# A change to a kernel

A Trainium2 kernel in raw Bass. Each change is traced through the code before it is run; then its result is given, and at the end why.

## The inputs

From the reference program:

~~~python
D_MODEL = 1024
BATCH = 1
SEQ = 256
DEPTH = 1
DEC_BATCH = 1
DEC_SEQ = 1024
PAST_LEN = 128
MIX_WIDTH = D_MODEL
ATTN_WIDTH = MIX_WIDTH // 2
FOURIER_WIDTH = MIX_WIDTH - ATTN_WIDTH
N_ATTN_HEADS = 4
ATTN_HEAD_V = ATTN_WIDTH // N_ATTN_HEADS
ATTN_HEAD_QK = ATTN_HEAD_V // 2
N_FOURIER_GROUPS = 4
FOURIER_GROUP = FOURIER_WIDTH // N_FOURIER_GROUPS
IN_PROJ_WIDTH = 3 * ATTN_WIDTH + FOURIER_WIDTH
Q_BLOCK = 128
PEER_HEADS = 8
PEER_N_KEYS = 128
PEER_N_EXPERTS = PEER_N_KEYS * PEER_N_KEYS
PEER_QUERY_DIM = 128
PEER_HALF = PEER_QUERY_DIM // 2
PEER_TOPK = 16
TOKEN_BLOCK = 128
LN_EPS = 1e-5
RMS_EPS = 1e-5
DEEPNORM_ALPHA = (2 * DEPTH) ** 0.25
DEEPNORM_BETA = (8 * DEPTH) ** -0.25
kernel_name = 'hybrid_diffattn_fnet_peer_encoder'
_drawn_inputs = setup_inputs
def setup_inputs(seed: int = 0) -> dict:
    key = jax.random.key(seed)
    ks = jax.random.split(key, 24)
    f32 = jnp.float32
    def nrm(k, shape, scale):
        return jax.random.normal(k, shape, f32) * scale
    col_scale = jnp.concatenate([jnp.ones((2 * ATTN_WIDTH,), f32),
                                 jnp.full((ATTN_WIDTH + FOURIER_WIDTH,), DEEPNORM_BETA, f32)])
    return {
        'x_prompt': nrm(ks[0], (BATCH, SEQ, D_MODEL), 1.0),
        'x_sample': nrm(ks[1], (DEC_BATCH, DEC_SEQ, D_MODEL), 1.0),
        'ln_in_g': 1.0 + nrm(ks[2], (D_MODEL,), 0.02),
        'ln_in_b': nrm(ks[3], (D_MODEL,), 0.02),
        'w_in': nrm(ks[4], (DEPTH, D_MODEL, IN_PROJ_WIDTH), D_MODEL ** -0.5) * col_scale,
        'lambda_q1': nrm(ks[5], (DEPTH, ATTN_HEAD_QK), 0.1),
        'lambda_k1': nrm(ks[6], (DEPTH, ATTN_HEAD_QK), 0.1),
        'lambda_q2': nrm(ks[7], (DEPTH, ATTN_HEAD_QK), 0.1),
        'lambda_k2': nrm(ks[8], (DEPTH, ATTN_HEAD_QK), 0.1),
        'subln_g': 1.0 + nrm(ks[9], (DEPTH, ATTN_HEAD_V), 0.02),
        'w_fourier': nrm(ks[10], (DEPTH, N_FOURIER_GROUPS, FOURIER_GROUP, FOURIER_GROUP),
                         FOURIER_GROUP ** -0.5 * DEEPNORM_BETA),
        'b_fourier': nrm(ks[11], (DEPTH, N_FOURIER_GROUPS, FOURIER_GROUP), 0.02),
        'w_out': nrm(ks[12], (DEPTH, MIX_WIDTH, D_MODEL), MIX_WIDTH ** -0.5 * DEEPNORM_BETA),
        'ln1_g': 1.0 + nrm(ks[13], (DEPTH, D_MODEL), 0.02),
        'ln1_b': nrm(ks[14], (DEPTH, D_MODEL), 0.02),
        'peer_wq': nrm(ks[15], (DEPTH, D_MODEL, PEER_HEADS * PEER_QUERY_DIM), D_MODEL ** -0.5),
        'peer_subkeys': nrm(ks[16], (DEPTH, PEER_HEADS, 2, PEER_N_KEYS, PEER_HALF), PEER_HALF ** -0.5),
        'peer_u': nrm(ks[17], (DEPTH, PEER_N_EXPERTS, D_MODEL), D_MODEL ** -0.5),
        'peer_v': nrm(ks[18], (DEPTH, PEER_N_EXPERTS, D_MODEL), DEEPNORM_BETA),
        'ln2_g': 1.0 + nrm(ks[19], (DEPTH, D_MODEL), 0.02),
        'ln2_b': nrm(ks[20], (DEPTH, D_MODEL), 0.02),
    }
def setup_inputs(seed=0):
    import zlib
    import numpy as np
    out = dict(_drawn_inputs(seed))
    spreads = {}
    factors = {}
    for name, (base, spread) in spreads.items():
        noise = np.random.default_rng([zlib.crc32(name.encode()), seed]).standard_normal(out[name].shape)
        drawn = base * np.exp(spread * noise) if base else spread * noise
        out[name] = __import__('jax').numpy.asarray(drawn.astype(out[name].dtype))
    for name, factor in factors.items():
        out[name] = (out[name] * factor).astype(out[name].dtype)
    return out
~~~

## The kernel

This version passes the check below. Parts that the changes do not touch are left out, as marked.

~~~python
from collections import namedtuple
from contextlib import ExitStack
import numpy as np
import concourse.bass as bass
from concourse import mybir
F32 = mybir.dt.float32
U32 = mybir.dt.uint32
F32R = mybir.dt.float32r
BF16 = mybir.dt.bfloat16
ALU = mybir.AluOpType
ACT = mybir.ActivationFunctionType
AX = mybir.AxisListType
P = 128
D = 1024
DC = D // P
S_PROMPT, S_SAMPLE = 256, 1024
NT = (S_PROMPT + S_SAMPLE) // P
T = NT * P
H = 4
HF = 4
DQK = 64
PH = 8
NK = 128
TOPK = 16
NSLOT = PH * TOPK
EPS = 1e-5
ALPHA = 2.0 ** 0.25
LAMBDA_INIT = 0.8 - 0.6
OUT_SCALE = 1.0 - LAMBDA_INIT
SLOPES = [2.0 ** (-8.0 * (h + 1) / H) for h in range(H)]
BATCHES = [(0, S_PROMPT // P), (S_PROMPT // P, S_SAMPLE // P)]
NT_P = S_PROMPT // P
DIST_W = 2 * S_SAMPLE - P
RING = 8
NG_P, NG_S = 2, 3
NG = NG_P + NG_S
RING_P = 8
KEPT = 4
FILL_BEFORE, FILL_UNIT, FILL_HALF = 216, 2, 4
FILL_BESIDE = 28
ACTS_AT_UNIT = 20
FILL_TRUNK = FILL_BEFORE + FILL_UNIT * (32 - 2)
assert FILL_BEFORE + ACTS_AT_UNIT * FILL_UNIT == NG_P * 128
ND = NT - NG
TD = ND * P
HN = TD // 2
ROUND = 4
NR = NK // ROUND
WHOLE = 2
U_SLOTS = 3
AHEAD = [ROUND * q + ROUND - 1 for q in range(1, NR, 2)][-16:]
COMPUTED = [c for c in range(NK) if c not in AHEAD]
AHEAD_SLOTS, EXP_AHEAD, GAINS_AHEAD = 3, len(AHEAD) - 3, len(AHEAD) - 6
NH = 2
HELD = range(NG - NH, NG)
HALF_AT = [0, 6, 12, 17, 22, 27, 32]
PIECES, GATES_A, GATES_B = 35, 25, 34
PIECES_AT = [7] * 5 + [0] + [6] * 5 + [5]
HELD_AT = [0, 6]
RING_1 = 5
PHASE_2 = (NH - 1) * 2 * NSLOT
assert NR == HALF_AT[-1] and sum(PIECES_AT) == NH * PIECES and len(PIECES_AT) <= NR
GB_T = 4
NB = P // GB_T
SCORES_AT, LOAD_AT, EXP_AT = 16, 18, 26
ROWS = [(2, 3)] * (NT - NG)
LOOKED = [*range(NG, NT), NT_P]
SCORED = [*range(NT_P), *HELD, *LOOKED]
assert RING == RING_P and 2 * HN == TD and 2 * NSLOT % RING_P == 0
WIDE_A, NARROW_B = 4, 4
NCAND = WIDE_A * TOPK + (TOPK - WIDE_A) * NARROW_B
assert all(a < WIDE_A or b < NARROW_B for a in range(TOPK) for b in range(TOPK) if (a + 1) * (b + 1) <= TOPK)
NEG = -3.0e38
LAST = [*range(NT_P, NG), *(NG + t for t in (2, 3, 0, 1, 4))]
LAST_PARTS = [(0, 2), (2, 3), (3, 4), (4, 5), (5, 7), (7, 8)]
DVE_ORDER = ("p 1 1 1 1 1 1 g0 1 l0 1 1 1 u3 g1 v0 l1 1 1 v1 g2 v2 l2 v3 u4 1 1 g3 1 l3 1 u5 1 1 u6 1 1 "
             "n 1 1 m a0 1 1 1 a1 *")
Scratch = namedtuple("Scratch", "scur cand pick vals idf pabf iab eidf posu pshift pquot iu which")
def token_blocks():
    return [(a, min(a + 512, T)) for a in range(0, T, 512)]
QUERY_BLOCKS = [(a, a + 2) for a in range(0, NT, 2)]
def build(nc, x, ln_g, ln_b, w_in, lq1, lk1, lq2, lk2, subln_g, w_f, b_f, w_out, ln1_g, ln1_b,
          wq, skt, pu, ut, pv, ln2_g, ln2_b, dft_sample, dft_prompt, dft_chan, gates, kept, held, hidden, out):
    ctx = ExitStack()
    with ctx:
        origin = (nc.sbuf_base + 31) // 32 * 32
        def sb(name, at, cols, dt=F32):
            assert origin + 4 * (at + cols) <= nc.sbuf_usable_end
            return nc.alloc_sbuf_tensor_at(name, [P, cols], dt, offset=origin + 4 * at)
        def sem(name):
            return ctx.enter_context(nc.semaphore(name))
        BIG, XLN, QK, WB, GB, SM = 0, 20480, 30720, 40960, 49152, 51200
        big = sb("big", BIG, NT * 2 * D)
        xln = sb("xln", XLN, NT * D)
        qk = sb("qk", QK, DC * T)
        wbuf = sb("wbuf", WB, 8 * D)
        gb = sb("gb", GB, 2 * D)
        ident = sb("ident", SM, P)
        idx_sb = sb("idx_sb", SM + P, NG * P, U32)
        small = sb("small", SM + (NG + 1) * P, 1240)
        ah_sb, al_sb = sb("ah_sb", BIG, 4 * TD, F32R), sb("al_sb", BIG + 4 * TD, 4 * TD, F32R)
        peer_sb = sb("peer_sb", BIG + 8 * TD, 2 * D)
        x_at = BIG + 8 * D
        assert 8 * TD + 2 * D <= 8 * D
        xh_sb, xl_sb = sb("xh_sb", x_at, DC * TD, F32R), sb("xl_sb", x_at + DC * TD, DC * TD, F32R)
        assert x_at >= BIG + 8 * D and x_at + 2 * DC * TD <= XLN
        vh_sb, vl_sb = sb("vh_sb", QK, 4 * D, F32R), sb("vl_sb", QK + 4 * D, 4 * D, F32R)
        v_raw = sb("v_raw", QK + 4 * D, 4 * D)
# ... lines 109 to 115 left out
        look_sb = sb("look_sb", look_at, GB + 2 * D - NG_S * NSLOT - look_at)
        assert x_at + 2 * DC * TD <= BIG + 18 * D
        vf = big[:, DC * T:].rearrange("p (t n) -> p t n", t=NT)
        xn = xln[:, :].rearrange("p (t n) -> p t n", t=NT)
        xtb = [big[:, 0:2 * D].rearrange("p (c t) -> p c t", c=DC), big[:, 2 * D:10 * D].rearrange("p (c t) -> p c t", c=DC)]
        qkb = [qk[:, 0:2 * D].rearrange("p (c t) -> p c t", c=DC), qk[:, 2 * D:10 * D].rearrange("p (c t) -> p c t", c=DC)]
        w_vf_p = big[:, 12 * D:20 * D].rearrange("p (m c n) -> p m c n", m=2, c=DC)
        w_out_p = big[:, 2 * D:10 * D].rearrange("p (c n) -> p c n", c=DC)
        wq_p = big[:, 12 * D:20 * D].rearrange("p (m c n) -> p m c n", m=8, c=DC)
        w8 = wbuf[:, :].rearrange("p (m c n) -> p m c n", m=8, c=DC)
        w2 = wbuf[:, :].rearrange("p (m c n) -> p m c n", m=2, c=DC)
# ... lines 127 to 129 left out
        def early(cols):
            a = early_at[0]
            early_at[0] += cols
            assert early_at[0] <= 10 * D
            return qk[:, a:a + cols]
        def consts(flat):
            return (flat[:, 0:P], flat[:, P:2 * P], flat[:, 2 * P:2 * P + HF * P].rearrange("p (g e) -> p g e", g=HF),
                    flat[:, 6 * P:6 * P + HF])
# ... lines 138 to 155 left out
        def sm(cols):
            a = n_small[0]
            n_small[0] += cols
            assert n_small[0] <= 1240
            return small[:, a:a + cols]
# ... lines 161 to 182 left out
        def wk(cols):
            a = at[0]
            at[0] += cols
            assert at[0] <= 8 * D
            return big[:, 12 * D + a:12 * D + a + cols]
        late_at = [0]
        def lk(cols):
            a = late_at[0]
            late_at[0] += cols
            assert look_at + late_at[0] <= GB + 2 * D - NG_S * NSLOT
            return look_sb[:, a:a + cols]
# ... lines 194 to 211 left out
        iab = pre.iab
        hot = big[:, 10 * D:12 * D].rearrange("p (w b n) -> p w b n", w=2, b=8)
        slot_t = wk(3 * P).rearrange("p (w t) -> p w t", w=3)
        xq = wk(3 * NSLOT).bitcast(BF16).rearrange("p (q c s) -> p q c s", q=3, c=2)
# ... lines 216 to 221 left out
        pick32 = hot_flat[:, 3 * NK:3 * NK + 32]
        idx = idx_sb[:, 0:NG * P].rearrange("p (t s) -> p t s", t=NG)
        fixed_p = [big[:, 0:D], big[:, D:2 * D], qk[:, 0:D], qk[:, D:2 * D]]
        ring_trunk = fixed_p + [xn[:, NT - KEPT + k, :] for k in range(KEPT)]
        ring_late = fixed_p + [big[:, (16 + k) * D:(17 + k) * D] for k in range(KEPT)]
        assert len(ring_trunk) == len(ring_late) == RING_P
        def row_p(n):
            return (ring_trunk if n < FILL_TRUNK else ring_late)[n % RING_P]
        act_p, coef_p, gact_p, gates_p = (big[:, 10 * D + 2 * k * NSLOT:10 * D + 2 * (k + 1) * NSLOT]
                                          .rearrange("p (t s) -> p t s", t=NG_P) for k in range(4))
        sum_p = big[:, 11 * D:12 * D]
        spread = [wbuf[:, :].rearrange("p (j t) -> p j t", j=NK), big[:, 0:8 * D].rearrange("p (j t) -> p j t", j=NK)]
        xh = xh_sb[:, :].rearrange("p (c t) -> p c t", c=DC)
        xl = xl_sb[:, :].rearrange("p (c t) -> p c t", c=DC)
# ... lines 236 to 241 left out
        vr = v_raw[:, :].rearrange("p (e d) -> p e d", e=ROUND)
        g_in_two = [gate_sb[:, 0:TD], big[:, 8 * TD + 2 * D:9 * TD + 2 * D]]
        hid = [gate_sb[:, TD:2 * TD], gate_sb[:, 2 * TD:3 * TD]]
        act, coef, gact = (big[:, 9 * TD + 2 * D + k * NSLOT:9 * TD + 2 * D + (k + 1) * NSLOT] for k in range(3))
        assert 9 * TD + 2 * D + 3 * NSLOT <= 8 * D
        ring = [peer_sb[:, 0:D], xn[:, 0, :], xn[:, 1, :]] + [late_sb[:, k * D:(k + 1) * D] for k in range(5)]
        assert len(ring) == RING
        xcur = peer_sb[:, D:2 * D]
        gates_g = gb[:, 2 * D - NG_S * NSLOT:2 * D].rearrange("p (t s) -> p t s", t=NG_S)
        staged = [wbuf[:, a * D:(a + 2) * D] for a in (0, 2)]
        u_ahead = [wbuf[:, (4 + k) * D:(5 + k) * D].rearrange("p (c i) -> p c i", c=DC) for k in range(AHEAD_SLOTS)]
        x_ahead = xtb[1][:, :, (NG - NT_P) * P:]
        hid_ahead = [gb[:, D:D + TD], wbuf[:, 7 * D:7 * D + TD]]
        assert D + TD <= 2 * D - NG_S * NSLOT
        gains_p = (big[:, 0:D], big[:, D:2 * D])
        gains_s = (big[:, 18 * D:19 * D], big[:, 19 * D:20 * D])
        twin = [ctx.enter_context(nc.psum_tensor(f"twin{b}", [P, 1024], F32)) for b in range(4)]
        wide = twin[2:]
        acc = [twin[2], twin[3], twin[1], twin[0], twin[1]]
        assert len(acc) == ND
        act_psum = [t[:, :].rearrange("p (h n) -> p h n", h=2) for t in twin[:2]]
        def bank(n):
            return twin[n // 2][:, 512 * (n % 2):512 * (n % 2) + 512]
        def score_bank(t, c):
            return bank(4 * t + c if t < NT_P else (6 if t in (*HELD, *LOOKED[:2]) else 2) + c % 2)
        x_in = [sem(f"x_in{t}") for t in range(NT)]
        gain_in = [sem(f"gain_in{k}") for k in range(3)]
        block_in = [sem(f"block_in{m}") for m in range(8)]
# ... lines 270 to 308 left out
        xh_mm, xh_ev, xl_ev = sem("xh_mm"), sem("xh_ev"), sem("xl_ev")
        u_in = [sem(f"u_in{k}") for k in range(U_SLOTS)]
        v_in = [sem(f"v_in{e}") for e in range(ROUND)]
        ua_in = [sem(f"ua_in{k}") for k in range(AHEAD_SLOTS)]
        ahead_mm, ahead_ev, ahead_in = sem("ahead_mm"), sem("ahead_ev"), sem("ahead_in")
        ahead_out = [sem(f"ahead_out{k}") for k in range(2)]
        held_out, held_in = sem("held_out"), sem("held_in")
        g_in = [sem(f"g_in{e}") for e in range(2)]
        uh_done, ul_done = sem("uh_done"), sem("ul_done")
        vh_done, vl_done = sem("vh_done"), sem("vl_done")
        h_mm, hid_done = sem("h_mm"), sem("hid_done")
        gated, ah_done, al_done = sem("gated"), sem("ah_done"), sem("al_done")
        y_mm, y_add = sem("y_mm"), sem("y_add")
        started = sem("started")
        x_cur = sem("x_cur")
        wholes = sem("wholes")
        row_in_p = [sem(f"row_in_p{k}") for k in range(RING_P)]
        row_used_p = [sem(f"row_used_p{k}") for k in range(RING_P)]
        acts_p, gacts_p, coefs_p = sem("acts_p"), sem("gacts_p"), sem("coefs_p")
        merged_p = sem("merged_p")
        kept_out = sem("kept_out")
        acts, gacts, coefs = sem("acts"), sem("gacts"), sem("coefs")
        merged = sem("merged")
        row_in, row_used = row_in_p, row_used_p
        y_done, y_out = sem("y_done"), sem("y_out")
        block = ctx.enter_context(nc.Block())
        turns, spent = [], [2 * NG_P * NSLOT // RING_P] * RING
        for n in range(2 * NG_S * NSLOT):
            k = n % (RING_1 if n < PHASE_2 else RING)
            turns.append((k, spent[k]))
            spent[k] += 1
        NA = ND - WHOLE
        def nth(c):
            return sum(1 for k in COMPUTED if k < c)
        def place_of(t):
            return SCORED.index(t)
        def items_of(q):
            h = max(k for k in range(2 * NG_S) if HALF_AT[k] <= q)
            mine = range(HALF_AT[h], HALF_AT[h + 1])
            pieces = [PIECES_AT[r] if r < len(PIECES_AT) else 0 for r in range(NR)]
            total = NSLOT + sum(pieces[r] for r in mine)
            share = [(7, 6)[r % 2] if r < NR - 1 else 3 for r in mine]
            ends = [total * sum(share[:r + 1 - mine[0]]) // sum(share) - sum(pieces[mine[0]:r + 1]) for r in mine]
            first = ends[q - mine[0] - 1] if q > mine[0] else 0
            slots = [("slot", h * NSLOT + n) for n in range(first, ends[q - mine[0]])]
            looks = [("look", sum(pieces[:q]) + n) for n in range(pieces[q])]
            if q < HALF_AT[1] and HELD[0] == NT_P:
                return looks + slots
            both = sorted([((k + 0.5) / len(x), x[k]) for x in (slots, looks) for k in range(len(x))])
            return [what for _, what in both]
        def round_of(piece):
            return next(r for r in range(NR) if sum(PIECES_AT[:r + 1]) > piece)
        @block.sync
        def _(sp):
# ... lines 363 to 365 left out
            def load_consts(b):
                cc, scn, wf, bf = four_c[b]
                sp.dma_start(cc, dft_chan[0]).then_inc(four_in, 16)
                sp.dma_start(scn, dft_chan[1]).then_inc(four_in, 16)
                sp.dma_start(wf, w_f.rearrange("g c e -> c g e")).then_inc(four_in, 16)
                sp.dma_start(bf, b_f.rearrange("g e -> e g"), allow_slow_non_contiguous=True).then_inc(four_in, 16)
            def load_gains(k, g, b):
                sp.dma_start(g_row, g.partition_broadcast(P)).then_inc(gain_in[k], 16)
                sp.dma_start(b_row, b.partition_broadcast(P)).then_inc(gain_in[k], 16)
# ... lines 375 to 420 left out
            for k in range(RING_P - KEPT, RING_P):
                sp.wait_ge(row_used_p[k], len(range(k, FILL_TRUNK, RING_P)))
            sp.wait_ge(kept_out, 16 * KEPT)
            for k in range(KEPT):
# ... lines 425 to 429 left out
            sp.dma_start(skb[1], skt.rearrange("c d h n -> (c d) h n")).then_inc(sk_in, 16)
            sp.wait_ge(wq_mm, 8 * len(QUERY_BLOCKS))
            def load_ahead(k):
                if k >= AHEAD_SLOTS:
                    sp.wait_ge(ahead_mm, k - AHEAD_SLOTS + 1)
                sp.dma_start(u_ahead[k % AHEAD_SLOTS].rearrange("p c i -> p (c i)"), ut[AHEAD[k]])\
                    .then_inc(ua_in[k % AHEAD_SLOTS], 16)
            for k in range(AHEAD_SLOTS):
                load_ahead(k)
            for k, t in enumerate(HELD):
                sp.wait_ge(sc_ev, 4 * place_of(t) + 4)
                sp.dma_start(held[k], staged[k]).then_inc(held_out, 16)
            for k in range(len(AHEAD)):
                if k == GAINS_AHEAD:
                    sp.wait_ge(merged_p, NG_P)
                    for rows, v in zip(gains_p, (ln2_g, ln2_b)):
                        sp.dma_start(rows, v.partition_broadcast(P)).then_inc(gain_in[2], 16)
                if k + AHEAD_SLOTS < len(AHEAD):
                    load_ahead(k + AHEAD_SLOTS)
                sp.wait_ge(ahead_ev, k + 1)
                sp.dma_start(hidden[k], hid_ahead[k % 2]).then_inc(ahead_out[k % 2], 16)
# ... lines 451 to 456 left out
            def store_gates(i, m):
                sp.wait_ge(g_ev, i * NB + (NB // 2 * (m + 1) + 4))
                sp.dma_start(g_by_i[:, :, bass.ds(i * P + 64 * m, 64)], spread[m]).then_inc(g_out[m], 16)
# ... lines 460 to 464 left out
            def load_u(n):
                if n >= U_SLOTS:
                    sp.wait_ge(h_mm, n - U_SLOTS + 1)
                sp.dma_start(u_raw[n % U_SLOTS][:, :], ut[COMPUTED[n]]).then_inc(u_in[n % U_SLOTS], 16)
            def load_hidden(c):
                sp.wait_ge(al_done, c - 1)
                sp.dma_start(hid[c % 2], hidden[AHEAD.index(c)]).then_inc(ahead_in, 16)
            def load_gates(c):
                if c >= 2:
                    sp.wait_ge(gated, c - 1)
                sp.dma_start(g_in_two[c % 2], gates[c]).then_inc(g_in[c % 2], 16)
            def load_v(q, e):
                if q:
                    sp.wait_ge(y_mm, q * NA)
                sp.dma_start(vr[:, e, :], v_by_j[q * ROUND + e]).then_inc(v_in[e], 16)
            def load_held(k):
                if k:
                    sp.wait_ge(retrieved, NT - NH + k)
                sp.dma_start(look.scur.rearrange("p r n -> p (r n)"), held[k]).then_inc(held_in, 16)
            sp.wait_ge(g_out[0], 16 * (ND + 1))
            for k in range(2):
                sp.wait_ge(ahead_out[k], 8 * len(AHEAD))
            load_u(0)
            sp.wait_ge(sc_ev, 4 * NT)
            load_u(1)
            store_gates(ND - 1, 1)
# ... lines 491 to 499 left out
            for e in range(2, ROUND):
                load_v(0, e)
            for q in range(NR):
                for e in range(ROUND):
                    if q:
                        load_v(q, e)
                for k in range(ROUND):
                    c = q * ROUND + k
                    if c in COMPUTED and nth(c) + U_SLOTS < len(COMPUTED):
                        load_u(nth(c) + U_SLOTS)
                    if c + 2 < NK:
                        load_gates(c + 2)
                    if c + 2 in AHEAD:
                        load_hidden(c + 2)
                for n in range(1, NH):
                    if q == HELD_AT[n] - 1:
                        load_held(n)
            sp.wait_ge(h_mm, len(COMPUTED) - 1)
            for rows, v in zip(gains_s, (ln2_g, ln2_b)):
                sp.dma_start(rows, v.partition_broadcast(P)).then_inc(gain_in[2], 16)
            for n, t in enumerate(LAST):
                sp.wait_ge(y_done, NT_P + n + 1)
                sp.dma_start(out[t * P:(t + 1) * P, :], xn[:, t, :]).then_inc(y_out, 16)
            sp.wait_ge(y_out, 16 * NT)
        @block.gpsimd
        def _(pool):
            pool.memset(ident[:, :], 0.0).then_inc(const_done, 1)
            pool.wait_ge(const_done, 1)
            pool.affine_select(out=ident[:, :], in_=ident[:, :], compare_op=ALU.not_equal, fill=1.0, base=0,
                               pattern=[[-1, P]], channel_multiplier=1).then_inc(const_done, 1)
            def distances_of(b):
                pool.iota(distb[b], pattern=[[-1, dist_w[b]]], base=BATCHES[b][1] * P - P, channel_multiplier=1,
                          allow_small_or_imprecise_dtypes=True).then_inc(iota_done, 1)
            def options(which):
                pool.iota(which, pattern=[[1, TOPK], [0, PH]], base=0, channel_multiplier=0,
                          allow_small_or_imprecise_dtypes=True).then_inc(iota_done, 1)
# ... lines 536 to 540 left out
            for n in range(2 * NG_P * NSLOT):
                v, t, c = n // (NG_P * NSLOT), n // NSLOT % NG_P, n % NSLOT
                if n == FILL_BEFORE:
                    pool.wait_ge(dft_mm, 3 * 2 * HF)
                    distances_of(1)
                if v == 0 and c == 0:
                    pool.wait_ge(retrieved, t + 1)
                    pool.sem_inc(slots_free, 1)
# ... lines 549 to 567 left out
            pool.wait_ge(iota_done, 5)
            pool.wait_ge(wq_mm, 8 * len(QUERY_BLOCKS))
            made = [0]
            def then(ins):
                made[0] += 1
                ins.then_inc(tab_step, 1)
                pool.wait_ge(tab_step, made[0])
# ... lines 575 to 631 left out
        def att_groups(u, k):
            return sum((BATCHES[b][1] + 3) // 4 for _, b, _ in units[:u]) + k // 4
        @block.scalar
        def _(act_e):
            def evac(dst, src, func=ACT.Copy, **kw):
                return nc.scalar.activation(dst, src, func, **kw)
            def take_std(which, t0, t1):
                act_e.wait_ge(var_done, which + 1)
                nc.scalar.activation(std[:, t0:t1], veps[:, t0:t1], ACT.Sqrt).then_inc(std_done, 1)
            def take_xt(b):
                t0, nt = BATCHES[b]
                for n in range(2 * t0, 2 * (t0 + nt)):
                    t, half = divmod(n, 2)
                    act_e.wait_ge(xt_mm, n + 1)
                    evac(xtb[b][:, 4 * half:4 * half + 4, (t - t0) * P:(t - t0 + 1) * P],
                         bank(n % 8).rearrange("p (c t) -> p c t", c=4)).then_inc(xt_ev, 1)
            def take_qk(b, m, a, w, n):
                act_e.wait_ge(qk_mm, n + 1)
                evac(qkb[b][:, m, a:a + w], bank(n % 4)[:, 0:w], scale=DQK ** -0.5 if m < 4 else 1.0)\
                    .then_inc(qk_ev, 1)
# ... lines 652 to 731 left out
            def load_scores(t, turn):
                if t:
                    act_e.wait_ge(sc_used, turn)
                for c in range(4):
                    act_e.wait_ge(sc_mm, 4 * place_of(t) + c + 1)
                    last = evac(pre.scur.rearrange("p r n -> p (r n)")[:, 512 * c:512 * c + 512], score_bank(t, c))
                    last.then_inc(sc_ev, 1)
                act_e.wait_ge(sc_ev, 4 * place_of(t) + 4)
                act_e.sem_inc(sc_cur, 1)
            def hold_scores(t):
                for c in range(4):
                    act_e.wait_ge(sc_mm, 4 * place_of(t) + c + 1)
                    evac(staged[t - HELD[0]][:, 512 * c:512 * c + 512], score_bank(t, c)).then_inc(sc_ev, 1)
            def gate_exps(turn):
                act_e.wait_ge(best_sub, turn + 1)
                flat = best.rearrange("p h k -> p (h k)")
                nc.scalar.activation(flat, flat, ACT.Exp).then_inc(gate_exp, 1)
# ... lines 749 to 764 left out
            for n in range(8, 24):
# ... lines 766 to 769 left out
                if n == 8 + 5:
                    gate_exps(0)
            gate_exps(1)
            act_e.wait_ge(retrieved, NT_P)
            take_vf(1)
            take_fourier(1, [1, 2])
            attend(1)
            take_ot(1)
            take_std(3, NT_P, NT)
            act_e.wait_ge(wo_mm, 2 * NT)
            for k in range(1, len(QUERY_BLOCKS)):
                take_queries(k)
            for t in HELD:
                hold_scores(t)
            load_scores(LOOKED[0], NT_P)
            for k in range(len(AHEAD)):
                if k == EXP_AHEAD:
                    gate_exps(NT_P)
                act_e.wait_ge(ahead_mm, k + 1)
                if k >= 2:
                    act_e.wait_ge(ahead_out[k % 2], 16 * (k // 2))
                evac(hid_ahead[k % 2].rearrange("p (h t) -> p h t", h=2), act_psum[k % 2][:, :, 0:HN],
                     ACT.Gelu_apprx_tanh).then_inc(ahead_ev, 1)
            load_scores(LOOKED[1], NT_P + 1)
            take_std(4, 0, NT_P)
            for k in range(2):
                act_e.wait_ge(ahead_out[k], 8 * len(AHEAD))
            act_e.wait_ge(held_out, 16 * NH)
            act_e.wait_ge(y_done, NT_P)
            def hot_j_rows(i, b):
                act_e.wait_ge(dist_mm, i * NB + b + 1)
                act_e.wait_ge(g_mm, i * NB + b + 1)
                nc.scalar.activation(hot[:, 1, 4 * (b % 2):4 * (b % 2) + GB_T, :].rearrange("p k n -> p (k n)"),
                                     bank(4 + b % 2), ACT.Relu, bias=iota_row[:, 1:2], scale=-1.0).then_inc(hot_j, 1)
            def hot_i_rows(i, b):
                at = ROWS[i][1]
# ... lines 806 to 813 left out
            def store_bank(i, b):
                if b % (NB // 2) == 0:
                    act_e.wait_ge(g_out[b // (NB // 2)], i * 16 + 16)
                act_e.wait_ge(g_mm, i * NB + b + 3)
                t0 = GB_T * (b % (NB // 2))
                evac(spread[b // (NB // 2)][:, :, t0:t0 + GB_T],
                     bank(6 + b % 2).rearrange("p (t j) -> p j t", t=GB_T)).then_inc(g_ev, 1)
            def spread_tile(i, left):
# ... lines 822 to 828 left out
                for b in range(NB + 2):
                    if left > 1 and b == LOAD_AT:
                        load_scores(LOOKED[i + 2], NT_P + i + 2)
                    if left > 0 and b == EXP_AT:
                        gate_exps(NT_P + i + 1)
                    if b < NB:
                        hot_j_rows(i, b)
# ... lines 836 to 849 left out
            def u_hi(n):
                act_e.wait_ge(u_in[n % U_SLOTS], 16 * (n // U_SLOTS + 1))
                evac(uh_sb[n % U_SLOTS][:, :], u_raw[n % U_SLOTS][:, :]).then_inc(uh_done, 1)
            def v_hi(q, e):
                act_e.wait_ge(v_in[e], 16 * (q + 1))
                evac(vh[:, e, :], vr[:, e, :]).then_inc(vh_done, 1)
            def load_x(g):
                evac(xcur, xn[:, NG_P + g, :]).then_inc(x_cur, 1)
            def peer_round(q):
                def gelu(e):
                    c = q * ROUND + e
                    if c in AHEAD:
                        return
                    act_e.wait_ge(h_mm, nth(c) + 1)
                    if c >= 2:
                        act_e.wait_ge(al_done, c - 1)
                    evac(hid[c % 2].rearrange("p (h t) -> p h t", h=2),
                         act_psum[c % 2][:, :, 0:HN], ACT.Gelu_apprx_tanh).then_inc(hid_done, 1)
                def gated_hi(e):
                    c = q * ROUND + e
                    act_e.wait_ge(gated, c + 1)
                    if q and e == 0:
                        act_e.wait_ge(y_mm, q * NA)
                    evac(ah[:, e, :], hid[c % 2]).then_inc(ah_done, 1)
                def next_u(k):
                    c = q * ROUND + k - U_SLOTS
                    if c in COMPUTED and nth(c) + U_SLOTS < len(COMPUTED):
                        u_hi(nth(c) + U_SLOTS)
                gelu(0)
                if q == 0:
                    act_e.wait_ge(g_out[1], 16 * (ND + 1))
                    load_x(0)
                gated_hi(0)
                next_u(3)
                v_hi(q, 0)
                gelu(1)
                v_hi(q, 1)
                gated_hi(1)
                v_hi(q, 2)
                gelu(2)
                v_hi(q, 3)
                gated_hi(2)
                next_u(4)
                gelu(3)
                gated_hi(3)
                next_u(5)
                next_u(6)
                for k in range(NH):
                    if q == round_of(k * PIECES + GATES_A):
                        gate_exps(NT - NH + k)
                for g in range(NG_S):
                    if q == HALF_AT[2 * g + 1] - 1:
                        act_e.wait_ge(acts, g + 1)
                        evac(gact, act, ACT.Gelu_apprx_tanh).then_inc(gacts, 1)
                    if g and q == HALF_AT[2 * g] - 1:
                        act_e.wait_ge(merged, g)
                        load_x(g)
            act_e.wait_ge(started, 1)
            for c in range(3):
                u_hi(c)
            for q in range(NR):
                peer_round(q)
            for n, (a, b) in enumerate(LAST_PARTS):
                act_e.wait_ge(var_done, 6 + n)
                nc.scalar.activation(std[:, NT_P + a:NT_P + b], veps[:, NT_P + a:NT_P + b], ACT.Sqrt).then_inc(std_done, 1)
        @block.tensor
        def _(pe):
# ... lines 917 to 931 left out
            def project_qk(b, m, a, w, n):
                if n >= 4:
                    pe.wait_ge(qk_ev, n - 3)
                for c in range(DC):
                    last = nc.tensor.matmul(bank(n % 4)[:, 0:w], w8[:, m, c, :], xtb[b][:, c, a:a + w],
                                            start=(c == 0), stop=(c == DC - 1))
                last.then_inc(qk_mm, 1)
# ... lines 939 to 1014 left out
            def attend(of):
                mine = [u for u, (_, b, _) in enumerate(units) if b == of]
                att_scores(mine[0], True)
                for u in mine:
                    if u < mine[-1]:
                        att_scores(u + 1, False)
                    mix_values(u)
# ... lines 1022 to 1113 left out
            for k in range(len(AHEAD)):
                pe.wait_ge(ua_in[k % AHEAD_SLOTS], 16 * (k // AHEAD_SLOTS + 1))
                if k >= 2:
                    pe.wait_ge(ahead_ev, k - 1)
# ... lines 1118 to 1123 left out
            pe.wait_ge(sc_ev, 4 * place_of(LOOKED[1]) + 4)
            pe.wait_ge(ahead_ev, len(AHEAD))
            pe.sem_inc(g_mm, 2)
            pe.wait_ge(tab_done, 32)
# ... lines 1128 to 1180 left out
            def activations(q, e):
                c, n = q * ROUND + e, nth(q * ROUND + e)
                k_u = n % U_SLOTS
                pe.wait_ge(uh_done, n + 1)
                pe.wait_ge(ul_done, n + 1)
                if c >= 2:
                    pe.wait_ge(hid_done, nth(c - 1) + 2)
                if e < 2:
                    pe.wait_ge(y_add, q * NA + (ND - 1 + e))
                for k in range(DC):
                    for lhs, rhs in ((uh, xh), (uh, xl), (ul, xh)):
                        for h in range(2):
                            last = nc.tensor.matmul(
                                act_psum[e % 2][:, h, 0:HN], lhs[k_u][:, k, :], rhs[:, k, h * HN:(h + 1) * HN],
                                start=(k == 0 and rhs is xh and lhs is uh), stop=(k == DC - 1 and lhs is ul))
                last.then_inc(h_mm, 1)
            def sums(q, first, final):
                def part(t, e):
                    toks = slice(t * P, (t + 1) * P)
                    begins = e == 0 and (t >= WHOLE or first)
                    ends = e == ROUND - 1 and (t >= WHOLE or final)
                    for n, (lhs, rhs) in enumerate(((ah, vh), (ah, vl), (al, vh))):
                        for h in range(2):
                            last = nc.tensor.matmul(
                                acc[t][:, 512 * h:512 * h + 512], lhs[:, e, toks],
                                rhs[:, e, 512 * h:512 * h + 512], start=(begins and n == 0), stop=(ends and n == 2))
                    return last
                def ready(e):
                    pe.wait_ge(ah_done, q * ROUND + (e + 1))
                    pe.wait_ge(al_done, q * ROUND + (e + 1))
                    pe.wait_ge(vh_done, q * ROUND + (e + 1))
                    pe.wait_ge(vl_done, q * ROUND + (e + 1))
                for t in range(WHOLE):
                    for e in range(ROUND - 1):
                        if t == 0:
                            ready(e)
                        part(t, e)
                pe.wait_ge(hid_done, nth(q * ROUND + ROUND) + 2)
                for t in range(WHOLE, ND - 1):
                    for e in range(ROUND):
                        if t == WHOLE and e == ROUND - 1:
                            ready(e)
                        last = part(t, e)
                    last.then_inc(y_mm, 1)
                for t in range(WHOLE):
                    last = part(t, ROUND - 1)
                    if final:
                        last.then_inc(y_mm, 1)
                pe.wait_ge(y_add, q * NA + (ND + 1))
                for e in range(ROUND):
                    last = part(ND - 1, e)
                last.then_inc(y_mm, 1)
            def peer_round(q, first=False, final=False):
                for e in range(ROUND):
                    if q * ROUND + e in COMPUTED:
                        activations(q, e)
                sums(q, first, final)
            peer_round(0, first=True)
            for q in range(1, NR - 1):
                peer_round(q)
            peer_round(NR - 1, final=True)
        @block.vector
        def _(dve):
            done = [0]
            def link(ins):
                done[0] += 1
                ins.then_inc(dve_chain, 1)
                dve.wait_ge(dve_chain, done[0])
            def ln_stats(t):
                for j in range(2):
                    link(nc.vector.bn_stats(stats[:, t, 6 * j:6 * j + 6], xn[:, t, 512 * j:512 * j + 512]))
                link(nc.vector.bn_aggr(mv[:, t, :], stats[:, t, :]))
# ... lines 1253 to 1263 left out
            def norm_in(which, t0, t1):
                for t in range(t0, t1):
                    dve.wait_ge(x_in[t], 16)
                    ln_stats(t)
                ln_apply(which, t0, t1, ln_in_done, 0, 32)
# ... lines 1269 to 1351 left out
            def prompt_acts():
                for m in range(NG_P * NSLOT - RING_P, NG_P * NSLOT):
                    dve.wait_ge(row_used_p[m % RING_P], m // RING_P + 1)
                dve.sem_inc(acts_p, 1)
            def prompt_coefs():
                dve.wait_ge(gacts_p, 1)
                nc.vector.tensor_tensor(coef_p, gact_p, gates_p, ALU.mult).then_inc(coefs_p, 1)
                for t in range(NG_P):
                    nc.vector.tensor_scalar(xn[:, t, :], xn[:, t, :], ALPHA, None, ALU.mult).then_inc(coefs_p, 1)
                dve.wait_ge(coefs_p, 1 + NG_P)
            def fill_unit(u):
                if u == ACTS_AT_UNIT:
                    prompt_acts()
                elif u == ACTS_AT_UNIT + 1:
                    prompt_coefs()
                else:
                    fill(FILL_UNIT)
# ... lines 1369 to 1381 left out
            def step(ins):
                steps[0] += 1
                ins.then_inc(chain, 1)
                dve.wait_ge(chain, steps[0])
            def behind(ins):
                steps[0] += 1
                ins.then_inc(chain, 1)
                if steps[0] > 1:
                    dve.wait_ge(chain, steps[0] - 1)
            def restart():
                dve.wait_ge(chain, steps[0])
                dve.sem_clear(chain)
                steps[0] = 0
            def u_lo(c):
                k = c % U_SLOTS
                dve.wait_ge(uh_done, c + 1)
                nc.vector.tensor_tensor(ul_sb[k][:, :], u_raw[k][:, :], uh_sb[k][:, :].bitcast(F32), ALU.subtract)\
                    .then_inc(ul_done, 1)
            def v_lo(q, e):
                dve.wait_ge(vh_done, q * ROUND + e + 1)
                nc.vector.tensor_tensor(vl[:, e, :], vr[:, e, :], vh[:, e, :].bitcast(F32), ALU.subtract)\
                    .then_inc(vl_done, 1)
            def retrieval(turn, w, tile, options):
                def begin():
                    if w is look:
                        dve.wait_ge(held_in, 16 * (turn - (NT - NH) + 1))
                    else:
                        dve.wait_ge(sc_cur, turn + 1)
                    dve.sem_inc(scores_seen, 1)
# ... lines 1411 to 1420 left out
                def rows(r, k):
                    if r == 0 and k == 0:
                        begin()
                    top8(k, [(w.vals[:, n, :], w.iu[:, n, :], w.scur[:, n, :]) for n in (r, r + 1)])
# ... lines 1425 to 1437 left out
                def heads(h, k):
                    top8(k, [(best[:, n, :], w.posu[:, n, :], w.cand[:, n, :]) for n in (h, h + 1)])
                def positions():
# ... lines 1441 to 1455 left out
                    step(nc.vector.tensor_tensor(w.pabf[:, 1, :].rearrange("p (k h) -> p h k", k=TOPK),
                                                 w.pquot[:, 2, :].rearrange("p (h k) -> p h k", h=PH),
                                                 w.pquot[:, 3, :].rearrange("p (h k) -> p h k", h=PH), ALU.subtract))
                def lookup(c, part):
                    shape = [P, TOPK, TOPK, PH]
                    p4 = w.pick.rearrange("p (a k h) -> p a k h", a=TOPK, k=TOPK)
# ... lines 1462 to 1494 left out
                def gates_a():
                    step(nc.vector.tensor_copy(mx8, best[:, :, 0]))
                    nc.vector.tensor_tensor(best, best, mx8.unsqueeze(2).broadcast_to([P, PH, TOPK]),
                                            ALU.subtract).then_inc(best_sub, 1)
# ... lines 1499 to 1556 left out
            for t in range(ND):
                nc.vector.tensor_scalar(xn[:, NG + t, :], xn[:, NG + t, :], ALPHA, None, ALU.mult)\
                    .then_inc(y_add, 1)
            for c in range(3):
                u_lo(c)
            def slot_done(n):
                k, before = turns[n]
                dve.wait_ge(row_used[k], before + 1)
            def slot(n):
# ... lines 1566 to 1568 left out
                if v == 0:
                    nc.vector.tensor_tensor_reduce(ring[k], ring[k], xcur, 1.0, 0.0, ALU.mult, ALU.add,
                                                   act[:, c:c + 1]).then_inc(row_used[k], 1)
                else:
                    into = (y, xcur)[c % 2]
                    if c >= 2:
                        slot_done(n - 2)
                    if c == 1:
                        nc.vector.tensor_scalar(into, ring[k], coef[:, c:c + 1], None, ALU.mult)\
                            .then_inc(row_used[k], 1)
                    else:
                        nc.vector.scalar_tensor_tensor(out=into, in0=ring[k], scalar=coef[:, c:c + 1], in1=into,
                                                       op0=ALU.mult, op1=ALU.add).then_inc(row_used[k], 1)
            def merge(g):
                for n in (2 * NSLOT * (g + 1) - 2, 2 * NSLOT * (g + 1) - 1):
                    slot_done(n)
                y = xn[:, NG_P + g, :]
                nc.vector.tensor_tensor(y, y, xcur, ALU.add).then_inc(merged, 1)
            def coefficients(g):
                for n in range(2 * NSLOT * g + NSLOT - RING, 2 * NSLOT * g + NSLOT):
                    slot_done(n)
                dve.sem_inc(acts, 1)
                dve.wait_ge(gacts, g + 1)
                nc.vector.tensor_tensor(coef, gact, gates_g[:, g, :], ALU.mult).then_inc(coefs, 1)
                nc.vector.tensor_scalar(xn[:, NG_P + g, :], xcur, ALPHA, None, ALU.mult).then_inc(coefs, 1)
                dve.wait_ge(coefs, g * 2 + 2)
            def gated_part(c):
                if c in AHEAD:
                    dve.wait_ge(ahead_in, 16 * (AHEAD.index(c) + 1))
                else:
                    dve.wait_ge(hid_done, nth(c) + 3)
                dve.wait_ge(g_in[c % 2], 16 * (c // 2 + 1))
                nc.vector.tensor_tensor(hid[c % 2], hid[c % 2], g_in_two[c % 2], ALU.mult).then_inc(gated, 1)
            def lo_part(c):
                dve.wait_ge(ah_done, c + 1)
                e = c % ROUND
                nc.vector.tensor_tensor(al[:, e, :], hid[c % 2], ah[:, e, :].bitcast(F32), ALU.subtract)\
                    .then_inc(al_done, 1)
            def add(q, k):
                t = WHOLE + k
                dve.wait_ge(y_mm, q * NA + k + 1 + (WHOLE if q == NR - 1 and t == ND - 1 else 0))
                dve.wait_ge(y_add, q * NA + ND + k)
                nc.vector.tensor_tensor(xn[:, NG + t, :], xn[:, NG + t, :], acc[t][:, :], ALU.add).then_inc(y_add, 1)
            def add_whole(t):
                dve.wait_ge(y_mm, (NR - 1) * NA + NA - 1 + t + 1)
                nc.vector.tensor_tensor(xn[:, NG + t, :], xn[:, NG + t, :], acc[t][:, :], ALU.add)\
                    .then_inc(wholes, 1)
                dve.wait_ge(wholes, t + 1)
            looks = []
            for k, t in enumerate(HELD):
                looks += retrieval(NT - NH + k, look, t, 6)
            assert len(looks) == NH * PIECES
            def item(what, n):
                if what == "slot":
                    slot(n)
                else:
                    looks[n]()
                    if n % PIECES == PIECES - 1:
                        restart()
            def peer_round(q):
                for g in range(NG_S):
                    if q == HALF_AT[2 * g]:
                        dve.wait_ge(x_cur, g + 1)
                    if q == HALF_AT[2 * g + 1]:
                        coefficients(g)
                todo = items_of(q)
                for what in DVE_ORDER.split():
                    if what == "p":
                        if q:
                            add(q - 1, NA - 1)
                    elif what[0] == "g":
                        gated_part(q * ROUND + int(what[1]))
                    elif what[0] == "l":
                        lo_part(q * ROUND + int(what[1]))
                    elif what[0] == "u":
                        c = q * ROUND + int(what[1]) - U_SLOTS
                        if c in COMPUTED and nth(c) + U_SLOTS < len(COMPUTED):
                            u_lo(nth(c) + U_SLOTS)
                    elif what[0] == "v":
                        v_lo(q, int(what[1]))
                    elif what[0] == "a":
                        add(q, int(what[1]))
                    elif what == "n":
                        if q == NR - 1:
                            last_part(0)
                    elif what == "m":
                        if q == NR - 1:
                            last_rows(0)
                    else:
                        for _ in range(len(todo) if what == "*" else min(1, len(todo))):
                            item(*todo.pop(0))
                assert not todo
                for g in range(NG_S):
                    if q == HALF_AT[2 * g + 2] - 1:
                        merge(g)
            def last_part(n):
                a, b = LAST_PARTS[n]
                own = slice(NT_P + a, NT_P + b)
                for p in range(a, b):
                    t = LAST[p]
                    if t < NG:
                        dve.wait_ge(merged, t - NT_P + 1)
                    elif t < NG + WHOLE:
                        add_whole(t - NG)
                    else:
                        k = t - NG - WHOLE
                        if k == NA - 1:
                            add(NR - 1, k)
                        dve.wait_ge(y_add, (NR - 1) * NA + ND + k + 1)
                    for j in range(2):
                        link(nc.vector.bn_stats(stats[:, t, 6 * j:6 * j + 6], xn[:, t, 512 * j:512 * j + 512]))
# ... lines 1680 to 1698 left out
def dft_tables(n, scale):
    a = 2.0 * np.pi * ((np.arange(n)[:, None] * np.arange(n)[None, :]) % n) / n
    return np.cos(a) * scale, np.sin(a) * scale
def kernel(**inputs):
# ... lines 1703 to 1723 left out
    for name, a in arrays.items():
        feed[f"in_{name}"] = _np.ascontiguousarray(a)
        args.append(nc.dram_tensor(f"in_{name}", a.shape, F32, kind="ExternalInput").ap())
    args.append(nc.dram_tensor("spread_gates", (NK, P, TD), F32, kind="Internal").ap())
    args.append(nc.dram_tensor("kept_rows", (KEPT * P, D), F32, kind="Internal").ap())
    args.append(nc.dram_tensor("held_scores", (NH, P, 2 * PH * NK), F32, kind="Internal").ap())
    args.append(nc.dram_tensor("hidden_ahead", (len(AHEAD), P, TD), F32, kind="Internal").ap())
    args.append(nc.dram_tensor("out_y", (T, D), F32, kind="ExternalOutput").ap())
# ... lines 1732 to 1736 left out
~~~

## The check

Each version is built for the chip and then run in the instruction-level simulator with its race detector on. The run must end, and the outputs must be finite and agree with the reference within bounds. A version can fail by a data race, a semaphore race, a deadlock, NaN or inf, wrong values, a read of memory that it has not written, or a refusal by the build. The simulator fills memory that was never written with NaN and refuses most reads of bytes that still belong to an earlier tile. The race detector takes semaphore waits and drains, with what follows from them, as order. Queue order serves between TensorE's matmuls and transposes, except in the row-tile case below; on another engine it does not order a compute instruction's write after an earlier compute instruction's read, whatever the distance. It also counts as data races, when nothing orders them, two engines on one PSUM bank and 32-partition quadrant, reads included; two matmuls from different row tiles of one tiling mode into one bank and quadrant; and two Pool instructions in which different Q7 cores both read or both write the same 16 partitions, the cores being counted from each operand's start partition. A wait on an engine's compute instruction covers its earlier compute instructions. Most reads of SBUF or PSUM bytes last written under another tensor's name are refused, padding included.

## Change 1, to the kernel above

~~~diff
--- before.py
+++ after.py
@@ -36,7 +36,7 @@
 NG = NG_P + NG_S
 RING_P = 8
 KEPT = 4
-FILL_BEFORE, FILL_UNIT, FILL_HALF = 216, 2, 4
+FILL_BEFORE, FILL_UNIT, FILL_HALF = 196, 3, 4
 FILL_BESIDE = 28
 ACTS_AT_UNIT = 20
 FILL_TRUNK = FILL_BEFORE + FILL_UNIT * (32 - 2)
@@ -48,9 +48,9 @@
 NR = NK // ROUND
 WHOLE = 2
 U_SLOTS = 3
-AHEAD = [ROUND * q + ROUND - 1 for q in range(1, NR, 2)][-16:]
+AHEAD = [ROUND * q + ROUND - 1 for q in range(1, NR, 2)][-14:]
 COMPUTED = [c for c in range(NK) if c not in AHEAD]
-AHEAD_SLOTS, EXP_AHEAD, GAINS_AHEAD = 3, len(AHEAD) - 3, len(AHEAD) - 6
+AHEAD_SLOTS, GAINS_AHEAD = 3, len(AHEAD) - 3
 NH = 2
 HELD = range(NG - NH, NG)
 HALF_AT = [0, 6, 12, 17, 22, 27, 32]
@@ -71,9 +71,11 @@
 NCAND = WIDE_A * TOPK + (TOPK - WIDE_A) * NARROW_B
 assert all(a < WIDE_A or b < NARROW_B for a in range(TOPK) for b in range(TOPK) if (a + 1) * (b + 1) <= TOPK)
 NEG = -3.0e38
-LAST = [*range(NT_P, NG), *(NG + t for t in (2, 3, 0, 1, 4))]
-LAST_PARTS = [(0, 2), (2, 3), (3, 4), (4, 5), (5, 7), (7, 8)]
-DVE_ORDER = ("p 1 1 1 1 1 1 g0 1 l0 1 1 1 u3 g1 v0 l1 1 1 v1 g2 v2 l2 v3 u4 1 1 g3 1 l3 1 u5 1 1 u6 1 1 "
+LAST = [*range(NT_P, NG), *(NG + t for t in (2, 3, 4, 0, 1))]
+LAST_PARTS = [(0, 2), (2, 3), (3, 4), (4, 5), (5, 6), (6, 8)]
+DVE_ORDER = ("p 1 1 1 1 1 g0 1 l0 v0 1 v1 1 1 g1 v2 l1 u3 v3 1 1 g2 1 u4 l2 1 1 1 g3 1 l3 1 u5 1 1 u6 1 1 1 "
+             "n 1 1 m a0 1 1 1 a1 *")
+DVE_AHEAD = ("p 1 1 1 1 1 g0 1 l0 v0 1 v1 1 g1 v2 l1 v3 1 g2 1 l2 g3 u3 l3 u4 1 1 1 u5 1 1 1 "
              "n 1 1 m a0 1 1 1 a1 *")
 Scratch = namedtuple("Scratch", "scur cand pick vals idf pabf iab eidf posu pshift pquot iu which")
 def token_blocks():
@@ -254,7 +256,8 @@
         hid_ahead = [gb[:, D:D + TD], wbuf[:, 7 * D:7 * D + TD]]
         assert D + TD <= 2 * D - NG_S * NSLOT
         gains_p = (big[:, 0:D], big[:, D:2 * D])
-        gains_s = (big[:, 18 * D:19 * D], big[:, 19 * D:20 * D])
+        gains_s = (wbuf[:, 0:D], wbuf[:, D:2 * D])
+        assert (len(COMPUTED) - 3) % U_SLOTS == 0
         twin = [ctx.enter_context(nc.psum_tensor(f"twin{b}", [P, 1024], F32)) for b in range(4)]
         wide = twin[2:]
         acc = [twin[2], twin[3], twin[1], twin[0], twin[1]]
@@ -322,6 +325,7 @@
         started = sem("started")
         x_cur = sem("x_cur")
         wholes = sem("wholes")
+        v_free = sem("v_free")
         row_in_p = [sem(f"row_in_p{k}") for k in range(RING_P)]
         row_used_p = [sem(f"row_used_p{k}") for k in range(RING_P)]
         acts_p, gacts_p, coefs_p = sem("acts_p"), sem("gacts_p"), sem("coefs_p")
@@ -475,7 +479,7 @@
                 sp.dma_start(g_in_two[c % 2], gates[c]).then_inc(g_in[c % 2], 16)
             def load_v(q, e):
                 if q:
-                    sp.wait_ge(y_mm, q * NA)
+                    sp.wait_ge(v_free, (q - 1) * ROUND + e + 1)
                 sp.dma_start(vr[:, e, :], v_by_j[q * ROUND + e]).then_inc(v_in[e], 16)
             def load_held(k):
                 if k:
@@ -514,7 +518,7 @@
                 for n in range(1, NH):
                     if q == HELD_AT[n] - 1:
                         load_held(n)
-            sp.wait_ge(h_mm, len(COMPUTED) - 1)
+            sp.wait_ge(h_mm, len(COMPUTED) - 2)
             for rows, v in zip(gains_s, (ln2_g, ln2_b)):
                 sp.dma_start(rows, v.partition_broadcast(P)).then_inc(gain_in[2], 16)
             for n, t in enumerate(LAST):
@@ -783,13 +787,12 @@
                 hold_scores(t)
             load_scores(LOOKED[0], NT_P)
             for k in range(len(AHEAD)):
-                if k == EXP_AHEAD:
-                    gate_exps(NT_P)
                 act_e.wait_ge(ahead_mm, k + 1)
                 if k >= 2:
                     act_e.wait_ge(ahead_out[k % 2], 16 * (k // 2))
                 evac(hid_ahead[k % 2].rearrange("p (h t) -> p h t", h=2), act_psum[k % 2][:, :, 0:HN],
                      ACT.Gelu_apprx_tanh).then_inc(ahead_ev, 1)
+            gate_exps(NT_P)
             load_scores(LOOKED[1], NT_P + 1)
             take_std(4, 0, NT_P)
             for k in range(2):
@@ -870,6 +873,8 @@
                     act_e.wait_ge(gated, c + 1)
                     if q and e == 0:
                         act_e.wait_ge(y_mm, q * NA)
+                    if q and e == ROUND - 1:
+                        act_e.wait_ge(v_free, q * ROUND)
                     evac(ah[:, e, :], hid[c % 2]).then_inc(ah_done, 1)
                 def next_u(k):
                     c = q * ROUND + k - U_SLOTS
@@ -880,15 +885,18 @@
                     act_e.wait_ge(g_out[1], 16 * (ND + 1))
                     load_x(0)
                 gated_hi(0)
-                next_u(3)
                 v_hi(q, 0)
+                v_hi(q, 1)
                 gelu(1)
-                v_hi(q, 1)
                 gated_hi(1)
                 v_hi(q, 2)
+                if q * ROUND + ROUND - 1 in COMPUTED:
+                    next_u(3)
+                v_hi(q, 3)
                 gelu(2)
-                v_hi(q, 3)
                 gated_hi(2)
+                if q * ROUND + ROUND - 1 in AHEAD:
+                    next_u(3)
                 next_u(4)
                 gelu(3)
                 gated_hi(3)
@@ -1222,14 +1230,18 @@
                             ready(e)
                         last = part(t, e)
                     last.then_inc(y_mm, 1)
+                pe.wait_ge(y_add, q * NA + (ND + 1))
+                for e in range(ROUND):
+                    last = part(ND - 1, e)
+                    if e < ROUND - 1 and not final:
+                        last.then_inc(v_free, 1)
+                last.then_inc(y_mm, 1)
                 for t in range(WHOLE):
                     last = part(t, ROUND - 1)
                     if final:
                         last.then_inc(y_mm, 1)
-                pe.wait_ge(y_add, q * NA + (ND + 1))
-                for e in range(ROUND):
-                    last = part(ND - 1, e)
-                last.then_inc(y_mm, 1)
+                if not final:
+                    last.then_inc(v_free, 1)
             def peer_round(q, first=False, final=False):
                 for e in range(ROUND):
                     if q * ROUND + e in COMPUTED:
@@ -1606,11 +1618,11 @@
                     .then_inc(al_done, 1)
             def add(q, k):
                 t = WHOLE + k
-                dve.wait_ge(y_mm, q * NA + k + 1 + (WHOLE if q == NR - 1 and t == ND - 1 else 0))
+                dve.wait_ge(y_mm, q * NA + k + 1)
                 dve.wait_ge(y_add, q * NA + ND + k)
                 nc.vector.tensor_tensor(xn[:, NG + t, :], xn[:, NG + t, :], acc[t][:, :], ALU.add).then_inc(y_add, 1)
             def add_whole(t):
-                dve.wait_ge(y_mm, (NR - 1) * NA + NA - 1 + t + 1)
+                dve.wait_ge(y_mm, NR * NA + t + 1)
                 nc.vector.tensor_tensor(xn[:, NG + t, :], xn[:, NG + t, :], acc[t][:, :], ALU.add)\
                     .then_inc(wholes, 1)
                 dve.wait_ge(wholes, t + 1)
@@ -1632,7 +1644,7 @@
                     if q == HALF_AT[2 * g + 1]:
                         coefficients(g)
                 todo = items_of(q)
-                for what in DVE_ORDER.split():
+                for what in (DVE_AHEAD if q * ROUND + ROUND - 1 in AHEAD else DVE_ORDER).split():
                     if what == "p":
                         if q:
                             add(q - 1, NA - 1)
~~~

### Trace

1. Hunks in order.
   - FILL_BEFORE 216→196 and FILL_UNIT 2→3 move the prompt row pacing (ring `row_p`, `row_used_p`).
   - AHEAD keeps 14 entries, GAINS_AHEAD is 11, EXP_AHEAD is gone.
   - LAST, LAST_PARTS and DVE_ORDER are reordered, and DVE_AHEAD is new.
   - `gains_s` moves from big[18D:20D] to wbuf[0:2D], with a modulo assert.
   - Semaphore `v_free` is new: `load_v` waits on it, and its PE increments are in `sums`.
   - SP's gain wait becomes `len(COMPUTED) - 2`.
   - `gate_exps(NT_P)` moves behind the ahead loop.
   - ACT gains a `v_free` wait before ah[3], and its v_hi, gelu and next_u calls move.
   - PE runs tile 4 before the last parts of tiles 0 and 1.
   - The `add` and `add_whole` thresholds change, and DVE picks its order by round.

2. Constants. 196+20*3 = 256 = NG_P*128, so the assert holds. FILL_TRUNK = 196+90 = 286. `prompt_acts` at unit 20 follows exactly 256 fills. For slot 4, SP waits for len(range(4,286,8)) = 36 uses, and the trunk fills give 36 (the last is n=284). Row 286 is the first late row and lands in slot 6. The pool waits at that boundary, the bodies of `fill` and `spread_unit`, and the split of the first 196 fills are left out. Pool's printed wait for dft_mm 24 moves to n=196, together with the DVE constant.

3. AHEAD is c = 23, 31, ..., 127 (q = 5, 7, ..., 31) and COMPUTED has 114 entries. (114-3)%3 = 0. Each hid_ahead half is stored 7 times, and the end wait is 8*14 = 112 = 16*7, which matches.

4. Can the moved `gate_exps(NT_P)` deadlock through SP's merged_p wait? SP now blocks at k=11 before storing 11, and ACT at k=13 needs ahead_out[1] >= 96, that is stores 1, 3, ..., 11. So ACT reaches the exps only after merged_p. In the old order, ACT at k=12 needed store 10, which was behind `merged_p` at k=10, and the exps came at k=13. So merged_p was already reached without that exp, and the passing run proves no dependence. The next ACT item, `load_scores(LOOKED[1], ...)`, still follows the exps.

5. PE counts on y_mm for round q: tile 2 gives 3q+1, tile 3 gives 3q+2, tile 4 gives 3q+3. `add(q,k)` waits 3q+k+1, which matches with k=2 for tile 4. In round 31 the counts are 94, 95, 96, then 97 and 98 for tiles 0 and 1. `add_whole(t)` waits 96+t+1, which matches.

6. PSUM. Tile 4 shares twin[1] with tile 2. PE waits y_add >= 3q+6, which is 5 scalings, 3q earlier adds and `add(q,0)`. Activations e=0 and e=1 of the next round wait 3q+4 and 3q+5 in the new q, meaning adds 1 and 2 of the previous round. The late parts of tiles 0 and 1 touch twin[2] and twin[3], so `add(q,2)` reading twin[1] meets no PE write.

7. y_mm = 3q no longer says that round q-1 is complete: part(0,3) and part(1,3) still read ah[3], al[3], vh[3] and vl[3]. Is any of these overwritten early?
   - ah[0..2] had their last reader in part(4,e), covered by y_mm.
   - ah[3] is written after `act_e.wait_ge(v_free, q * ROUND)`. PE gives 4 per round, the fourth on part(1,3), so 4q means everything is read.
   - al[3] follows ah_done of that same c, and so follows the wait.

8. v_raw and vl share bytes (both at QK + 4D). `load_v(q,e)` waits v_free >= 4(q-1)+e+1. For e<3 that is part(4,e), after tiles 0 to 3 read slot e. For e=3 it is part(1,3). At q=1 the thresholds are 1..4; at q=31 they are 121..124, and rounds 0..30 supply 124. v_hi writes vh after v_in, hence after the same wait. No race is left here.

9. ACT against DVE, ordinary round. ACT: gelu0, ah0, v0, v1, gelu1, ah1, v2, u3, v3, gelu2, ah2, u4, gelu3, ah3, u5, u6. DVE: g0 l0 v0 v1 g1 v2 l1 u3 v3 g2 u4 l2 g3 l3 u5 u6. DVE u4 needs ACT's next_u(4) behind ah2, which needs g2, already issued. gelu(3) needs al_done 4q+2, which is l1, and activations(q,3) need u3, before g3. gelu(2) needs l0. No cycle appears.

10. AHEAD round. nth(4q)+3 is the next round's first n, so u3 may come late. ACT does next_u(3) and next_u(4) after ah2, then ah3. DVE does g2 l2 g3 u3 l3 u4 u5. g3 needs `load_hidden`, which waits al_done 4q+2 (l1 done). The load for u4 (c=4q+1) is issued before that SP wait, and the load for u5 after it, with l1 already past. The missing u6 would be c=4q+3, outside COMPUTED, so it does nothing.

11. SP blocks at `load_v(q,3)` until PE finishes round q-1, the same point as the old y_mm wait. PE's end of round q-1 needs u, v and gates already issued. ACT's early v_hi(q,3) depends only on that.

12. Exps for held tiles: piece 25 is in round 3 and piece 34 in round 4; pieces 60 and 69 fall in rounds 10 and 11. ACT's exps at the end of rounds 3 and 10 come between, whatever the order inside a round.

13. Gains. h_mm >= 112 means n=111 is finished, and 111%3 = 0, so u slot 0 is never read again; n=112 and 113 use slots 1 and 2. Does wbuf[0:2D] hold exactly slot 0? The placement is in lines left out. The old pair (112 entries, wait 111, n=110, slot 2) fits gains over slot 2, and the assert names slot 0. SP reaches the load after al_done 126, which l1 of round 31 supplies before `m`. The write and the later read both use wbuf.

14. LAST = 2,3,4,7,8,9,5,6. Part (5,6) is tile 9 with k=2 and runs add(31,2) on y_mm 96; part (6,8) runs add_whole 0 and 1. There are still six parts, matching ACT's var_done 6+n. q=31 uses DVE_AHEAD, which keeps n, m, a0 and a1.

15. Weighing: every printed count and order closes. What remains is the hidden fill pacing and the u-slot placement. The riskiest new access is the write of ah[3] and vr[3] while tiles 0 and 1 may still read slot 3; `last.then_inc(v_free, 1)` after part(1,3), with the waits at 4q, closes it. The forecast is a pass.

Verdict before the run: it passes the check (chance of passing: 82 in 100).

### Result

The version passed the check. It also gave the right result on a Trainium2 chip.

## Why change 1 passed

A near version failed with a data race:

~~~text
RaceCondition: Single-core race (core 0)
WRITE(big_49) without proper synchronization with prior op READ(uh_sb2_67) which is PE instruction #12502, but this WRITE is only synchronized with PE instructions through #12498. The current op is SDMA packets on HWDGE queue of SP (qSPDynamicHW) engines 0,1,2,3,4,5,6,7,8,9,10,11,12,13,14,15 (#505 on engine 0).
Prior Instruction I-26100 :  PE Matmult out=[dt.float32@twin0_set+512:[[1024, 128], [1, 320]]] in=[dt.float32r@xl_sb_61_set+320:[[5120, 128], [1, 320]], dt.float32r@uh_sb2_67_set:[[1024, 128], [1, 128]]] start_tensor_calc=False stop_tensor_calc=False tile_size=(128, 128) tile_position=(0, 0) 
[cut]
~~~

From that version to this one:

~~~diff
--- before.py
+++ after.py
@@ -257,5 +257,6 @@
         assert D + TD <= 2 * D - NG_S * NSLOT
         gains_p = (big[:, 0:D], big[:, D:2 * D])
-        gains_s = (big[:, 18 * D:19 * D], big[:, 19 * D:20 * D])
+        gains_s = (wbuf[:, 0:D], wbuf[:, D:2 * D])
+        assert (len(COMPUTED) - 3) % U_SLOTS == 0
         twin = [ctx.enter_context(nc.psum_tensor(f"twin{b}", [P, 1024], F32)) for b in range(4)]
         wide = twin[2:]
@@ -518,5 +519,5 @@
                     if q == HELD_AT[n] - 1:
                         load_held(n)
-            sp.wait_ge(h_mm, len(COMPUTED) - 1)
+            sp.wait_ge(h_mm, len(COMPUTED) - 2)
             for rows, v in zip(gains_s, (ln2_g, ln2_b)):
                 sp.dma_start(rows, v.partition_broadcast(P)).then_inc(gain_in[2], 16)
~~~

The easiest break was the final gain load, which lands on U-slot bytes the last matmuls may still read. AHEAD now has 14 entries, so COMPUTED has 114, and the last activation is n=113 (c=126), slot 113%3 = 2. `sp.wait_ge(h_mm, len(COMPUTED) - 2)` waits for 112, so n=111, the last user of slot 0, is finished. n=112 and n=113 read slots 1 and 2. The assert ties slot 0 to that count, and `gains_s` now lies in `wbuf`.

The near version kept big[18D:20D] and waited for h_mm 113, that is n=112. Its message names a DMA write to `big_49` against a PE read of `uh_sb2_67`, instruction #12502, with order only through #12498. The matmul writes `twin0_set+512`, the second half of `act_psum[0]`, which fits c=126, n=113, the only activation that h_mm 113 leaves uncovered. With 112 entries the same lines were safe: waiting for 111 finished n=110, slot 2, and n=111 used slot 0.

The rule comes from the code's slot arithmetic; the message confirms the overlap. The early V refill holds through `v_free`: the e<3 increments follow part(4,e), and the last follows part(1,3).

The trace in hindsight. The forecast was right. Step 13 decided it: h_mm 112 finishes n=111, slot 0, while 112 and 113 use slots 1 and 2, and the old gains fitted slot 2. Steps 7 and 8 close the other real risk, the reuse of V and ah slots. Step 13 rested on left-out lines for the slot placement and step 2 for the fill pacing. The pass shows that neither is a fault in this version, without printing the placement; the near message shows only that the old bytes overlapped `uh_sb2`.

To carry over. When a change alters how many items cycle through a ring, recompute which slot the last item uses and whether any later write over a slot, guarded by a count near the end, still waits for that slot's last reader.
